# Attention and convolution block followed by a product-key expert layer

A Trainium2 kernel in raw Bass, and a series of changes to it. Each change is traced through the code, then its result is given.

Each engine runs its own instruction stream, and hand-placed semaphores order the streams. For each of four 128-token tiles, VectorE's `select` finds the top 16 key pairs per head with GpSimd's help in `by_expert`; TensorE transposes the result in `sel_T`, and `transposed` unpacks it into `selT`. `one_hots` then turns four tokens at a time into two one-hot halves of a slot of `one`, a ring of four (`OH`) of which slots 2 and 3 share bytes with `sc2`, and `token_gates` multiplies the halves into a PSUM bank that ScalarE copies out in `gates`. `one_r` tells TensorE that a slot is filled, and `gt_mm`, which TensorE starts at 4, tells the writer that a slot is free again. Matmuls of the expert layer's first product run between these steps, and later loops weigh the activations and form the second product.

## The inputs

The reference program's inputs, by name, type and shape:

~~~text
x: float32 [1, 512, 1024]
c: float32 [1, 1024]
w_mod: float32 [1, 1024, 6144]
b_mod: float32 [1, 6144]
w_in: float32 [1, 1024, 4616]
b_f: float32 [1, 8]
conv_w: float32 [1, 31, 512]
conv_b: float32 [1, 512]
conv_ln_g: float32 [1, 512]
conv_ln_b: float32 [1, 512]
w_attn_out: float32 [1, 512, 1024]
w_conv_out: float32 [1, 512, 1024]
w_out: float32 [1, 1024, 1024]
ln1_g: float32 [1, 1024]
ln1_b: float32 [1, 1024]
peer_wq: float32 [1, 1024, 1024]
peer_sub_keys: float32 [1, 2, 128, 64]
peer_u: float32 [1, 16384, 1024]
peer_v: float32 [1, 16384, 1024]
ln2_g: float32 [1, 1024]
ln2_b: float32 [1, 1024]
~~~

## The kernel

This version passes the check below. Parts that the changes do not touch are left out, as marked.

~~~python
from contextlib import ExitStack
import concourse.bass as bass
from concourse import mybir
F32 = mybir.dt.float32
F32R = mybir.dt.float32r
I32 = mybir.dt.int32
U32 = mybir.dt.uint32
ALU = mybir.AluOpType
ACT = mybir.ActivationFunctionType
AX = mybir.AxisListType.X
P = 128
D = 1024
T = 512
KD = D // P
TT = T // P
HEADS = 8
DH = 64
AW = HEADS * DH
AT = AW // P
CC = 512
CT = CC // P
TAPS = 31
PH = 8
NK = 128
TOPK = 16
MODT = 6 * D // P
EPS = 1e-5
ALPHA = 2.0 ** 0.25
NEG = -3.0e38
HALF = D // 2
Q0, K0, F0, V0, C0, G0 = 0, 4, 8, 9, 13, 21
Y0, O0, W0, NBLK = 37, 45, 53, 61
RAW = 4
SPL = 3
STREAM = [("mod", 0), ("mod", 8), ("mod", 1), ("mod", 9), ("w", 0), ("mod", 2), ("w", 1), ("mod", 10), ("w", 2)]
# ... lines 36 to 41 left out
AT_STREAM = {e: s for s, e in enumerate(STREAM)}
RECTS = [(0, 1, 16), (1, 1, 8), (2, 2, 5), (4, 4, 3), (8, 8, 1)]
NCAND = sum(na * nb for _, na, nb in RECTS)
CH = NK
GR = 8
LEAD = 16
TB = 64
NTB = T // TB
TOK = 4
NBT = P // TOK
OH = 4
PRE_T, PRE_G, FILL = 12, 4, 8
PER = PRE_T + PRE_G
PRE = TT * PER + FILL
PS = 8
VR = 4
def build(nc, x, cb, b_modc, w_modt, wblk, b_fc, conv_wc, conv_vec, keys_t, u_t, v_tab, rows, out):
    with ExitStack() as ctx:
        KB = 1024
        base = (nc.sbuf_base + 31) // 32 * 32
        def sb(name, shape, dt, kb):
            return nc.alloc_sbuf_tensor_at(name, shape, dt, offset=base + int(kb * KB))
        def sem(name):
            return ctx.enter_context(nc.semaphore(name))
        bank = [ctx.enter_context(nc.psum_tensor(f"bank{i}", [P, 512], F32)) for i in range(8)]
# ... lines 67 to 112 left out
        sc2 = sb("sc2", [P, 2 * PH, NK], F32, 112)
        one = [sb(f"one{i}", [P, 2, TOK, NK], F32, kb) for i, kb in enumerate((184, 188, 112, 116))]
        selT = sb("selT", [P, 3, P], F32, 199)
        outg = sb("outg", [P, TT, D], F32, 149)
        dg1 = sb("dg1", [P, KD, P], F32, 189)
# ... lines 118 to 128 left out
        ident = small("ident", [P, P], F32)
        iota = small("iota", [P, NK], F32)
        consts = small("consts", [P, P], F32)
        modc = small("modc", [P, MODT], F32)
# ... lines 133 to 155 left out
        gates_dram = nc.dram_tensor("gates_by_key", [NTB, P, NK, TB], F32, kind="Internal").ap()
        gel_dram = nc.dram_tensor("gelu_ahead", [PRE // 4, P, 4, T], F32, kind="Internal").ap()
        x1_dram = nc.dram_tensor("x_after_first", [TT, P, D], F32, kind="Internal").ap()
# ... lines 159 to 203 left out
        conv_mm = sem("conv_mm")
        conv_c = sem("conv_c")
        conv_q = sem("conv_q")
        conv_v = sem("conv_v")
        conv_s = sem("conv_s")
        conv_y = sem("conv_y")
        conv_a = sem("conv_a")
        part_hi = sem("part_hi")
        part_lo = sem("part_lo")
        y_free = sem("y_free")
        m_raw = sem("m_raw")
        g_dg = sem("g_dg")
        g_mm = sem("g_mm")
        g_row = sem("g_row")
        row_in = sem("row_in")
        x_again = sem("x_again")
        x1_in = sem("x1_in")
        o1_mm = sem("o1_mm")
        x1_r = sem("x1_r")
        x1_out = sem("x1_out")
        sc_mm = sem("sc_mm")
        sc_read = sem("sc_read")
        gate_sub = sem("gate_sub")
        gate_exp = sem("gate_exp")
        sel_r = sem("sel_r")
        selT_mm = sem("selT_mm")
        selT_sb = sem("selT_sb")
        eq_r = sem("eq_r")
        eqm_r = sem("eqm_r")
        one_r = sem("one_r")
        gt_mm = sem("gt_mm")
        gt_sb = sem("gt_sb")
        stage_out = [sem(f"stage_out{i}") for i in range(2)]
        gel_out = sem("gel_out")
        back_in = [sem(f"back_in{i}") for i in range(4)]
        u_in = [sem(f"u_in{i}") for i in range(RAW)]
        u_hi = sem("u_hi")
        u_lo = sem("u_lo")
        u_mm = sem("u_mm")
        gel_r = sem("gel_r")
        w_mul = sem("w_mul")
        w_hi = sem("w_hi")
        w_lo = sem("w_lo")
        v_in = [sem(f"v_in{i}") for i in range(VR)]
        v_hi = sem("v_hi")
        v_lo = sem("v_lo")
        v_mm = sem("v_mm")
        g_in = [sem(f"g_in{i}") for i in range(2)]
        pv_mm = sem("pv_mm")
        pv_add = sem("pv_add")
        fin_in = sem("fin_in")
        y_r = sem("y_r")
        y_out = sem("y_out")
        alone = sem("alone")
        class Chain:
            def __init__(self, eng, s):
                self.eng, self.s, self.n, self.turn = eng, s, 0, 0
            def link(self, ins):
                self.n += 1
                ins.then_inc(self.s, 1)
                self.eng.wait_ge(self.s, self.turn + self.n)
                if not isinstance(self.turn, int):
                    self.eng.sem_inc(alone, 1)
        def need(eng, s, value):
            if not isinstance(value, int) or value > 0:
                eng.wait_ge(s, value)
        def v_slot(n, last):
            if last and 8 <= n < 12:
                return vhi2[:, n - 8, :], vlo2[:, n - 8, :]
            return vhi[:, n % VR, :], vlo[:, n % VR, :]
        def v_before(n, last):
            if last and n >= 8:
                return n - 8 if n >= 12 else None
            return n - VR
        def w_parts(n):
            return (whi0, wlo0) if n == 0 else (whi[:, n % SPL, :], wlo[:, n % SPL, :])
        Y_BANK = (0, 2, 6, 4)
        TILES = list(range(V0)) + list(range(C0, Y0))
# ... lines 282 to 292 left out
        def tri(q):
            return P * q * (q + 1) // 2
        v_half = v_tab.rearrange("(c e) (h d) -> c h e d", e=P, h=2)
        NG = CH // GR
        FIRST = PRE // GR
        LOOP = (NG - 3 - FIRST) // 2
        assert GR * FIRST == PRE and FIRST + 2 * LOOP == NG - 3 and FIRST % 2 == 1
        def u_beside(g):
            return PRE <= GR * g + LEAD < CH
        block = ctx.enter_context(nc.Block())
        @block.sync
        def _(sp):
# ... lines 305 to 310 left out
            def stream(s):
                kind, n = STREAM[s]
                if s >= RAW:
                    sp.wait_ge(raw_free, s - RAW + 1)
                sp.dma_start(raw[:, s % RAW, :], w_modt[n] if kind == "mod" else wblk[n]).then_inc(raw_in[s % RAW], 16)
# ... lines 316 to 328 left out
            def load_u(c, slot):
                need(sp, u_lo, c - RAW + 1)
                src = u_t[c] if isinstance(c, int) else u_t[bass.ds(c, 1)].rearrange("o p d -> (o p) d")
                sp.dma_start(raw[:, slot, :], src).then_inc(u_in[slot], 16)
            def load_v(g, k, half):
                n, c = half * GR + k, GR * g + k
                need(sp, v_lo, 16 * g + n - VR + 1)
                src = v_half[c, half] if isinstance(c, int) else \
                    v_half[bass.ds(c, 1), half].rearrange("o e d -> (o e) d")
                sp.dma_start(vraw[:, n % VR, :], src).then_inc(v_in[n % VR], 16)
# ... lines 339 to 346 left out
            for c in range(PRE_T):
                load_u(c, c % RAW)
                if c % 4 == 3 and c > 3:
                    store_gel(c // 4 - 1, c // 4 - 1)
            with sp.Fori(0, TT - 1) as it:
                for i in range(PER // 4):
                    for j in range(4):
                        load_u(PER * it + (PRE_T + 4 * i + j), j)
                    store_gel(PER // 4 * it + (PRE_T // 4 + i - 1), (PRE_T // 4 + i - 1) % (PS // 4))
            for c in range(PRE - FILL - PRE_G, PRE):
                load_u(c, c % RAW)
# ... lines 358 to 372 left out
            for g in range(FIRST):
                group(g, u_beside(g))
            with sp.Fori(0, LOOP) as it:
                group(2 * it + FIRST, True)
                group(2 * it + (FIRST + 1), True)
            group(NG - 3, True)
            sp.wait_ge(x1_out, 16)
# ... lines 380 to 397 left out
            sp.wait_ge(y_out, 16 * (TT + 1))
        @block.gpsimd
        def _(pool):
            ch = Chain(pool, pch)
            ch.link(nc.gpsimd.memset(ident[:], 0.0))
            ch.link(nc.gpsimd.affine_select(out=ident[:], in_=ident[:], compare_op=ALU.not_equal, fill=1.0,
                                            base=0, pattern=[[-1, P]], channel_multiplier=1))
            nc.gpsimd.iota(iota[:], pattern=[[1, NK]], base=0, channel_multiplier=0,
                           allow_small_or_imprecise_dtypes=True)
            nc.gpsimd.memset(consts[:], 1.0 / CC)
            ch.link(nc.gpsimd.memset(hc[:, :, 0:TAPS - 1], 0.0))
            ch.link(nc.gpsimd.memset(qa[DH:DH + 2, :, :], 1.0))
            nc.gpsimd.memset(ka[DH:DH + 2, :, :], 1.0).then_inc(const_r, 1)
            pool.wait_ge(const_r, 1)
            pool.wait_ge(xa_r, 2)
            ch.link(nc.gpsimd.memset(mask[:], 0.0))
            nc.gpsimd.affine_select(out=mask[:], in_=mask[:], compare_op=ALU.is_ge, fill=NEG,
                                    base=T - P, pattern=[[-1, T]], channel_multiplier=1).then_inc(mask_r, 1)
            i = CT - 1
            pool.wait_ge(small_in, 64)
            pool.wait_ge(hc_r, CT)
            pool.wait_ge(aug_in, 16 * 2 * HEADS)
            ch.link(nc.gpsimd.tensor_scalar(conv[:, i, :], hc[:, i, 0:T], convw[:, i, 0:1], convv[:, 0, i:i + 1],
                                            ALU.mult, ALU.add))
            for k in range(1, TAPS):
                ch.link(nc.gpsimd.tensor_scalar(ptmp[:], hc[:, i, k:k + T], convw[:, i, k:k + 1], None, ALU.mult))
                ch.link(nc.gpsimd.tensor_tensor(conv[:, i, :], conv[:, i, :], ptmp[:], ALU.add))
            pool.nop().then_inc(conv_p, 1)
            pool.wait_ge(o_mm, HEADS)
            for t in range(TT):
                pool.dma_start(xres[:, t, :], x[t * P:(t + 1) * P, :]).then_inc(x_again, 16)
            for i in range(2):
                pool.dma_start(rows1[:, 1 + i, :], rows[i:i + 1].broadcast_to([P, D])).then_inc(row_in, 16)
            pool.wait_ge(blk_mm, O0)
            nc.gpsimd.memset(keys[:], 0.0).then_inc(const_r, 1)
            def gain_bias(dst, src, rows_of, t):
                ch.link(nc.gpsimd.tensor_tensor(src[:, t, :], src[:, t, :], rows_of[:, 1, :], ALU.mult))
                return nc.gpsimd.tensor_tensor(dst[:, t, :], src[:, t, :], rows_of[:, 2, :], ALU.add)
            pool.wait_ge(row_in, 32)
            for i, t in enumerate((3, 2)):
                pool.wait_ge(xa_r, 3 + i)
                gain_bias(xres, outg, rows1, t).then_inc(x1_p, 1)
            pool.wait_ge(x1_p, 2)
            pool.wait_ge(x1_r, 2)
            pool.dma_start(x1_dram.rearrange("t p d -> p t d"), xres[:]).then_inc(x1_out, 16)
            def by_expert(t):
                for h in range(PH):
                    pool.wait_ge(eq_r, 8 * t + (h + 1))
                    nc.gpsimd.tensor_tensor(eq[:, h % 2], eq[:, h % 2],
                                            ecand[:, h, :].unsqueeze(1).broadcast_to([P, TOPK, NCAND]),
                                            ALU.mult).then_inc(eqm_r, 1)
            by_expert(0)
            with pool.Fori(0, TT - 1) as it:
                by_expert(it + 1)
            for i in range(2):
                pool.wait_ge(stage_out[i], 16 * (NTB // 2 + 1))
            def load_g(pr, slot):
                need(pool, w_mul, 2 * pr - 2)
                src = gates_dram[:, :, bass.ds(2 * pr, 2), :].rearrange("b p i t -> p b i t")
                pool.dma_start(gring[:, slot], src).then_inc(g_in[slot], 16)
            for pr in range(PRE // 2):
                load_g(pr, pr % 2)
                pool.wait_ge(gel_out, 16 * (pr // 2 + 2))
                pool.dma_start(gback[:, pr % 4], gel_dram[pr // 2, :, 2 * (pr % 2):2 * (pr % 2) + 2, :]
                               ).then_inc(back_in[pr % 4], 16)
            with pool.Fori(PRE // 4, CH // 4) as it:
                load_g(2 * it, 0)
                load_g(2 * it + 1, 1)
            pool.wait_ge(fin_in, 32)
            for t in range(3):
                pool.wait_ge(xa_r, 6 + t + 1)
                nc.gpsimd.tensor_tensor(xfin[:, t, :], acc[:, t, :], rows2[:, 2, :], ALU.add).then_inc(y_p, 1)
        @block.scalar
        def _(act):
            ch = Chain(act, ach)
            def hi(n):
                s = AT_STREAM[("w", n)]
                act.wait_ge(raw_in[s % RAW], 16 * (s // RAW + 1))
                need(act, blk_mm, n - SPL + 1 if n > SPL else 0)
                nc.scalar.activation(w_parts(n)[0][:, :], raw[:, s % RAW, :], ACT.Copy).then_inc(blk_hi, 1)
            def root(done, ts=slice(0, TT)):
                act.wait_ge(var_r, done)
                nc.scalar.activation(sq[:, 1, ts], sq[:, 0, ts], ACT.Sqrt).then_inc(dev_r, 1)
            def modulated(sh, sc, first, biased):
                for kd in range(KD):
# ... lines 483 to 489 left out
            def scaled(dst, src, t):
                return nc.scalar.activation(dst[:, t, :], src[:, t, :], ACT.Identity, scale=sq[:, 2, t:t + 1],
                                            bias=sq[:, 3, t:t + 1])
# ... lines 493 to 503 left out
            for n in range(G0):
                if n > 1:
                    hi(n + 2)
                if n < F0:
                    act.wait_ge(blk_mm, n + 1)
                    dst = qa if n < K0 else ka
                    for r in range(2):
                        ins = nc.scalar.activation(dst[0:DH, 2 * (n % 4) + r, :],
                                                   bank[z_bank[n]][r * DH:(r + 1) * DH, :], ACT.Copy,
                                                   scale=DH ** -0.5 if n < K0 else 1.0)
                    ins.then_inc(z_act, 1)
                elif n == V0 + 1:
                    act.wait_ge(f_log, 1)
# ... lines 517 to 528 left out
            def exp_tile(h, q):
                act.wait_ge(nmax, 4 * h + q + 1)
                w = P * (q + 1)
                nc.scalar.activation(prob[:, tri(q):tri(q) + w], bank[4 + q % 2][:, 0:w], ACT.Exp,
                                     bias=att_s[:, 1, q:q + 1], accum_out=att_s[:, 2, q:q + 1]).then_inc(p_exp, 1)
            def probs_T(h, q):
                act.wait_ge(pT_mm, 4 * h + q + 1)
                nc.scalar.activation(probT[:, 0:q + 1, q * P:(q + 1) * P],
                                     bank[6 + q % 2][:, 0:P * (q + 1)].rearrange("p (k c) -> p k c", c=P),
                                     ACT.Copy).then_inc(pT_sb, 1)
            def head_out(h):
                act.wait_ge(o_mm, h + 1)
                nc.scalar.activation(attT[(h % 2) * DH:(h % 2 + 1) * DH, h // 2, :], bank[3][0:DH, :],
                                     ACT.Copy).then_inc(o_sb, 1)
            def gate_tile(n):
                act.wait_ge(blk_mm, n + 1)
                m = (n - G0) % KD
                nc.scalar.activation((ga if n < G0 + KD else gb)[:, m, :], bank[z_bank[n]][:, :],
                                     ACT.Sigmoid).then_inc(z_act, 1)
            def att_part(i):
                act.wait_ge(o_sb, 2 * i + 2)
                nc.scalar.activation(att_hi[:, i, :], attT[:, i, :], ACT.Copy).then_inc(part_hi, 1)
# ... lines 551 to 608 left out
            def part_u(c, slot):
                act.wait_ge(u_in[slot % RAW], 16 * (c // RAW + 1) if isinstance(c, int) else 4 * c + 16 - 4 * (slot % RAW))
                need(act, u_mm, c - 1)
                nc.scalar.activation(whi[:, slot % 2, :], raw[:, slot % RAW, :], ACT.Copy).then_inc(u_hi, 1)
            def gelu(c, slot, buf=gel):
                act.wait_ge(u_mm, c + 1)
                if buf is gel:
                    act.wait_ge(w_mul, c - LEAD + 1)
                nc.scalar.activation(buf[:, slot, :], bank[slot % 2][:, :], ACT.Gelu_apprx_tanh).then_inc(gel_r, 1)
# ... lines 618 to 624 left out
            def gates(t, b):
                s, t0 = b // (TB // TOK), b % (TB // TOK) * TOK
                if t0 == 0:
                    act.wait_ge(stage_out[s], 16 * t + 16)
                act.wait_ge(gt_mm, NBT * t + (b + 1 + OH))
                nc.scalar.activation(stage[:, s, :, t0:t0 + TOK].rearrange("p i t -> p t i"),
                                     bank[2 + b % 2][:, :].rearrange("p (t i) -> p t i", t=TOK),
                                     ACT.Copy).then_inc(gt_sb, 1)
                if t0 == TB - TOK:
                    act.wait_ge(gt_sb, NBT * t + (b + 1 + 2))
                    dst = gates_dram[2 * t + s] if isinstance(t, int) else \
                        gates_dram[bass.ds(2 * t + s, 1)].rearrange("o p i t -> (o p) i t")
# ... lines 637 to 643 left out
            def laying(t, c0, p0):
                for b in range(NBT):
                    if b % 8 == 1:
                        ahead(c0 + b // 8, p0 + b // 8)
                    gates(t, b)
# ... lines 649 to 652 left out
            selecting(0, 0, 0)
            with act.Fori(0, TT - 1) as it:
                selecting(it + 1, PER * it + PRE_T, PRE_T)
                laying(it, PER * it + 2 * PRE_T, 2 * PRE_T)
            laying(TT - 1, PRE - FILL - PRE_G, PRE - FILL - PRE_G)
            def part_w(c, k):
                act.wait_ge(w_mul, c + 1)
                nc.scalar.activation(eh[:, k, :], wf[:, k % 2, :], ACT.Copy).then_inc(w_hi, 1)
            def part_v(g, n, last=False):
                act.wait_ge(v_in[n % VR], 16 * (4 * g + n // VR + 1))
                before = v_before(n, last)
                if before is not None:
                    need(act, v_mm, 16 * g + before + 1)
                hi_slot, _ = v_slot(n, last)
# ... lines 667 to 700 left out
            for g in range(FIRST):
                group(g, g % 2, u_beside(g), u_beside(g + 1))
            with act.Fori(0, LOOP) as it:
                group(2 * it + FIRST, 1, True, True)
                group(2 * it + (FIRST + 1), 0, True, True)
            group(NG - 3, 1, True, False)
            group(NG - 2, 0, False, False)
# ... lines 708 to 715 left out
        def _(dve):
# ... lines 717 to 719 left out
            def until(n):
                while done[0] <= AT_STREAM[("w", n)]:
                    entry()
# ... lines 723 to 736 left out
            def bn(src, t, i):
                return nc.vector.bn_stats(stats[:, t, i, :], src[:, t, i * HALF:(i + 1) * HALF])
            def scales(last, roots, between=lambda: None, shift=True, ts=slice(0, TT), meanwhile=None):
                link(last)
                between()
                for t in range(ts.start, ts.stop):
                    last = nc.vector.bn_aggr(mv[:, t, :], stats[:, t, :, :].rearrange("p a b -> p (a b)"))
                link(last)
                nc.vector.tensor_scalar(sq[:, 0, ts], mv[:, ts, 1], EPS, None, ALU.add).then_inc(var_r, 1)
                if meanwhile is not None:
                    link(meanwhile())
# ... lines 748 to 757 left out
            def scaled(dst, src, t):
                return nc.vector.tensor_scalar(dst[:, t, :], src[:, t, :], mv[:, t, 0:1], sq[:, 2, t:t + 1],
                                               ALU.subtract, ALU.mult)
            def centred(dst, src, rows_of, t):
                return nc.vector.scalar_tensor_tensor(out=dst[:, t, :], in0=src[:, t, :], scalar=mv[:, t, 0:1],
                                                      in1=rows_of[:, 1, :], op0=ALU.subtract, op1=ALU.mult)
            def finished(dst, src, rows_of, t, cut=slice(0, D)):
                return nc.vector.scalar_tensor_tensor(out=dst[:, t, cut], in0=src[:, t, cut],
                                                      scalar=sq[:, 2, t:t + 1], in1=rows_of[:, 2, cut],
                                                      op0=ALU.mult, op1=ALU.add)
            def low_part(kd, before):
                dve.wait_ge(a_hi, before + kd + 1)
                nc.vector.tensor_tensor(act_lo[:, kd, :], uraw[:, kd, :], act_hi[:, kd, :].bitcast(F32),
                                        ALU.subtract).then_inc(a_lo, 1)
            def bias(m, n, one):
                link(nc.vector.tensor_tensor(modc[:, m:m + n], modc[:, m:m + n], bmod[:, m:m + n], ALU.add))
                if one:
                    link(nc.vector.tensor_scalar(modc[:, m:m + n], modc[:, m:m + n], 1.0, None, ALU.add))
# ... lines 776 to 797 left out
            for n in range(G0):
# ... lines 799 to 806 left out
                elif n == V0 + 2:
# ... lines 808 to 810 left out
                    link(nc.vector.tensor_tensor_scan(frow[:, 0, :], frow[:, 1, :], frow[:, 2, :], 0.0,
                                                      ALU.mult, ALU.add))
                    nc.vector.tensor_scalar(frow[:, 1, :], frow[:, 0, :], -1.0, None, ALU.mult).then_inc(f_ready, 1)
                elif n == C0 - 1:
                    dve.wait_ge(v_mm1, 1)
# ... lines 816 to 825 left out
            def score_max(h, q):
                dve.wait_ge(s_mm, 4 * h + q + 1)
                w = P * (q + 1)
                link(nc.vector.tensor_tensor_reduce(out=bank[4 + q % 2][:, 0:w], in0=bank[4 + q % 2][:, 0:w],
                                                    in1=mask[:, T - w:T], scale=1.0, scalar=NEG,
                                                    op0=ALU.add, op1=ALU.max, accum_out=att_s[:, 0, q:q + 1]))
                nc.vector.tensor_scalar(att_s[:, 1, q:q + 1], att_s[:, 0, q:q + 1], -1.0, None,
                                        ALU.mult).then_inc(nmax, 1)
            def prob_norm(h, q):
# ... lines 835 to 837 left out
                nc.vector.tensor_scalar(prob[:, tri(q):tri(q) + w], prob[:, tri(q):tri(q) + w], att_s[:, 3, q:q + 1],
                                        None, ALU.mult).then_inc(p_norm, 1)
            DC = CT - 1
            taps = [(k, i) for k in range(TAPS) for i in range(DC)]
# ... lines 842 to 851 left out
            def att_part(i):
                dve.wait_ge(part_hi, i + 1)
                nc.vector.tensor_tensor(att_lo[:, i, :], attT[:, i, :], att_hi[:, i, :].bitcast(F32),
                                        ALU.subtract).then_inc(part_lo, 1)
# ... lines 856 to 858 left out
            for h in range(HEADS):
# ... lines 860 to 866 left out
                score_max(h, 3)
                for j in range(2 * h * share, min((2 * h + 1) * share, len(taps))):
                    tap(j)
                prob_norm(h, 2)
                prob_norm(h, 3)
                until(n + 3)
                for j in range((2 * h + 1) * share, min((2 * h + 2) * share, len(taps))):
                    tap(j)
                if h > 4:
                    att_part(h - 5)
            def diagonals(dst, m0):
                for m in range(KD):
                    last = nc.vector.tensor_scalar(dst[:, m, :], ident[:], modc[:, m0 + m:m0 + m + 1], None, ALU.mult)
                last.then_inc(g_dg, 1)
            att_part(AT - 1)
# ... lines 882 to 895 left out
            dve.wait_ge(conv_mm, 2)
            nc.vector.tensor_scalar(rbc[:, 0, :], bank[5][:, :], EPS, None, ALU.add).then_inc(conv_v, 1)
            merge(1, ga, Y0 + 1)
            dve.wait_ge(conv_s, 1)
# ... lines 900 to 945 left out
            def plus_x(t, half):
                cut = slice(half * HALF, (half + 1) * HALF)
                return nc.vector.scalar_tensor_tensor(out=xres[:, t, cut], in0=xres[:, t, cut], scalar=ALPHA,
                                                      in1=outg[:, t, cut], op0=ALU.mult, op1=ALU.add)
# ... lines 950 to 994 left out
            def low_u(c, slot):
                dve.wait_ge(u_hi, c + 1)
                nc.vector.tensor_tensor(wlo[:, slot % 2, :], raw[:, slot % RAW, :],
                                        whi[:, slot % 2, :].bitcast(F32), ALU.subtract).then_inc(u_lo, 1)
            def best(lists, top, idx, spare, between, free=None):
                for o, v in zip(top, lists):
                    last = nc.vector.max(o[:, 0:8], v)
# ... lines 1002 to 1008 left out
                link(last)
                if free is not None:
                    nc.vector.nop().then_inc(free, 1)
                between()
# ... lines 1013 to 1020 left out
            def select(t, c0, p0):
                split = [0]
                def ahead():
                    if split[0] < PRE_T:
                        split[0] += 1
                        low_u(c0 + split[0], (p0 + split[0]) % PS)
                ahead()
                dve.wait_ge(sc_mm, t + 1)
                dve.sem_inc(alone, 1)
                best([bank[4 + h // 2][:, (h % 2) * 256 + s * NK:(h % 2) * 256 + (s + 1) * NK] for h, s in both],
                     [sv[:, h, s, :] for h, s in both], [si[:, h, s, :] for h, s in both],
                     [sc2[:, 2 * h + s, :] for h, s in both], ahead, sc_read)
                ahead()
                link(nc.vector.tensor_copy(sif[:], si[:]))
                link(nc.vector.tensor_scalar(sif[:, :, 0, :], sif[:, :, 0, :], float(NK), None, ALU.mult))
                for src, dst in ((sv, cand), (sif, ecand)):
                    off = 0
                    for a, na, nb in RECTS:
                        shape = [P, PH, na, nb]
                        last = nc.vector.tensor_tensor(
                            dst[:, :, off:off + na * nb].rearrange("p h (a b) -> p h a b", b=nb),
                            src[:, :, 0, a:a + na].unsqueeze(3).broadcast_to(shape),
                            src[:, :, 1, 0:nb].unsqueeze(2).broadcast_to(shape), ALU.add)
                        off += na * nb
                link(last)
                best([cand[:, h, :] for h in heads], [cv[:, h, :] for h in heads],
                     [pos[:, h, :] for h in heads], [cand2[:, h, :] for h in heads],
                     lambda: split[0] < 6 and ahead())
                ahead()
                nc.vector.tensor_copy(posf[:], pos[:])
                link(nc.vector.tensor_copy(gsum[:, 1, :], cv[:, :, 0]))
                nc.vector.tensor_tensor(cv[:], cv[:], gsum[:, 1, :].unsqueeze(2).broadcast_to([P, PH, TOPK]),
                                        ALU.subtract).then_inc(gate_sub, 1)
                def compare(h):
                    shape = [P, TOPK, NCAND]
                    nc.vector.tensor_tensor(eq[:, h % 2], posf[:, h, :].unsqueeze(2).broadcast_to(shape),
                                            iota[:, 0:NCAND].unsqueeze(1).broadcast_to(shape),
                                            ALU.is_equal).then_inc(eq_r, 1)
                compare(0)
                compare(1)
                for h in heads:
                    if h % 2 == 1:
                        ahead()
                    dve.wait_ge(eqm_r, 8 * t + (h + 1))
                    link(nc.vector.tensor_reduce(sel[:, 0, h, :], eq[:, h % 2], AX, ALU.add))
                    if h + 2 < PH:
                        compare(h + 2)
                dve.wait_ge(gate_exp, t + 1)
                link(nc.vector.tensor_reduce(gsum[:, 0, :], sel[:, 1, :, :], AX, ALU.add))
                link(nc.vector.reciprocal(gsum[:, 1, :], gsum[:, 0, :]))
                nc.vector.tensor_tensor(sel[:, 1, :, :], sel[:, 1, :, :],
                                        gsum[:, 1, :].unsqueeze(2).broadcast_to([P, PH, TOPK]),
                                        ALU.mult).then_inc(sel_r, 1)
                while split[0] < PRE_T:
                    ahead()
            def transposed(t):
                dve.wait_ge(selT_mm, t + 1)
                nc.vector.tensor_copy(selT[:, 2, :], bank[2][:, P:2 * P])
                link(nc.vector.tensor_copy(selI[:, 0, :], bank[2][:, 0:P]))
                link(nc.vector.tensor_scalar(selI[:, 1, :], selI[:, 0, :], NK - 1, None, ALU.bitwise_and))
                link(nc.vector.tensor_scalar(selI[:, 0, :], selI[:, 0, :], NK.bit_length() - 1, None,
                                             ALU.logical_shift_right))
                link(nc.vector.tensor_copy(selT[:, 0:2, :], selI[:]))
                nc.vector.nop().then_inc(selT_sb, 1)
            def one_hots(t, c0, p0):
                for b in range(NBT):
                    if b % 8 == 6:
                        low_u(c0 + (b // 8 + 1), (p0 + b // 8 + 1) % PS)
                    dve.wait_ge(gt_mm, NBT * t + (b + 1))
                    row = one[b % OH]
                    for j in range(TOK):
                        k = b * TOK + j
                        nc.vector.tensor_scalar(row[:, 0, j, :], iota[:], selT[:, 1, k:k + 1], None, ALU.is_equal)
                        ins = nc.vector.tensor_scalar(row[:, 1, j, :], iota[:], selT[:, 0, k:k + 1],
                                                      selT[:, 2, k:k + 1], ALU.is_equal, ALU.mult)
                    ins.then_inc(one_r, 1)
            low_u(0, 0)
            n0 = ch.n
            select(0, 0, 0)
            transposed(0)
            per = ch.n - n0
            with dve.Fori(0, TT - 1) as it:
                ch.turn = it * per
                select(it + 1, PER * it + PRE_T, PRE_T)
                one_hots(it, PER * it + 2 * PRE_T, 2 * PRE_T)
                transposed(it + 1)
            ch.turn = 0
            ch.n = n0 + TT * per
            one_hots(TT - 1, PRE - FILL - PRE_G, PRE - FILL - PRE_G)
            def weigh(g, k, slot):
                c = GR * g + k
                if isinstance(c, int) and c < PRE:
                    dve.wait_ge(back_in[c // 2 % 4], 16 * (c // 8 + 1))
                    src = gback[:, c // 2 % 4, c % 2, :]
                else:
                    dve.wait_ge(gel_r, c + 1)
                    src = gel[:, slot, :]
                s = (k // 2) % 2
                dve.wait_ge(g_in[s], 16 * (2 * g + k // 4 + 1))
                need(dve, v_mm, 16 * g + k - 7)
                need(dve, w_lo, c - 1)
                nc.vector.tensor_tensor(wf[:, k % 2, :].rearrange("p (b t) -> p b t", t=TB),
                                        src.rearrange("p (b t) -> p b t", t=TB),
                                        gring[:, s, :, k % 2, :], ALU.mult).then_inc(w_mul, 1)
            def low_w(g, k):
                dve.wait_ge(w_hi, GR * g + k + 1)
                nc.vector.tensor_tensor(el[:, k, :], wf[:, k % 2, :], eh[:, k, :].bitcast(F32),
                                        ALU.subtract).then_inc(w_lo, 1)
            def low_v(g, n, last=False):
                dve.wait_ge(v_hi, 16 * g + n + 1)
                hi_slot, lo_slot = v_slot(n, last)
                nc.vector.tensor_tensor(lo_slot, vraw[:, n % VR, :], hi_slot.bitcast(F32),
                                        ALU.subtract).then_inc(v_lo, 1)
            def wait_sum(g, half, t):
                if t < TT - 1 or (isinstance(g, int) and g == NG - 1 and half == 1):
                    dve.wait_ge(pv_mm, 6 * g + 3 * half + t + 1)
                else:
                    dve.wait_ge(v_mm, 16 * g + GR * half + GR)
# ... lines 1139 to 1153 left out
            def last_gated(t, half):
                cut = slice(half * HALF, (half + 1) * HALF)
                wait_sum(NG - 1, half, t)
                nc.vector.tensor_tensor(acc[:, t, cut], bank[2 + t][:, :], rows2[:, 0, cut],
                                        ALU.mult).then_inc(pv_add, 1)
            def last_sum(t, half):
                cut = slice(half * HALF, (half + 1) * HALF)
                dve.wait_ge(pv_add, 8 * (NG - 1) + 4 * half + t + 1)
                link(nc.vector.tensor_tensor(xfin[:, t, cut], xfin[:, t, cut], acc[:, t, cut], ALU.add))
                return bn(xfin, t, half)
# ... lines 1164 to 1221 left out
            for g in range(FIRST):
                group(g, g % 2, u_beside(g), u_beside(g + 1), (True, "second", False)[min(g, 2)])
            with dve.Fori(0, LOOP) as it:
                group(2 * it + FIRST, 1, True, True)
                group(2 * it + (FIRST + 1), 0, True, True)
            group(NG - 3, 1, True, False)
            group(NG - 2, 0, False, False)
# ... lines 1229 to 1237 left out
        def _(pe):
            mm = nc.tensor.matmul
            def three(o, wh, wl, mh, ml, start, stop):
                mm(o, wh, mh, start=start, stop=False)
                mm(o, wh, ml, start=False, stop=False)
                return mm(o, wl, mh, start=False, stop=stop)
# ... lines 1244 to 1258 left out
            def low_ready(n):
                pe.wait_ge(raw_free, AT_STREAM[("w", n)] + 1)
# ... lines 1261 to 1267 left out
            def side_by_side(n, count, before, banks_read):
                low_ready(n)
                pe.wait_ge(u_raw, banks_read)
                for kd in range(KD):
                    pe.wait_ge(a_lo, before + kd + 1)
                    for i in range(count):
# ... lines 1274 to 1279 left out
                        if kd == KD - 1:
                            last.then_inc(blk_mm, 1)
            def rows_block(n, b, o0, blocks=1, tile_done=None):
                for i in range(blocks):
                    low_ready(n + i)
                for t in range(TT):
                    for kk in range(2 * blocks):
# ... lines 1287 to 1290 left out
                        last = three(bank[o0 + t][:, :], act_hi[:, kd, c], act_lo[:, kd, c],
                                     whi[:, s, w], wlo[:, s, w], kd == 0, kd == KD - 1)
                    if t < TT - 1 and tile_done is not None:
                        last.then_inc(tile_done, 1)
                last.then_inc(blk_mm, blocks)
# ... lines 1296 to 1307 left out
            def scores(h, q):
                need(pe, p_exp, 4 * h + q - 1)
                w = P * (q + 1)
                mm(bank[4 + q % 2][:, 0:w], qa[:, h, q * P:(q + 1) * P], ka[:, h, 0:w],
                   start=True, stop=True).then_inc(s_mm, 1)
# ... lines 1313 to 1382 left out
            for half in range(2):
                for b in range(4):
                    if half == 0:
                        pe.wait_ge(a_lo, KD + 2 * b + 2)
                    if half == 0 or b < 2:
                        rows_block(O0 + 4 * half + b, b, 4 * half, 1, o1_mm if b == 3 else None)
                    elif b == 2:
                        rows_block(O0 + 4 * half + b, b, 4 * half, 2, o1_mm)
# ... lines 1391 to 1398 left out
                pe.wait_ge(z_act, len(by_act) + h - 1)
                tile(W0 + h, bank[h % 2][:, :])
            pe.wait_ge(small_in, 96)
            pe.wait_ge(z_act, len(by_act) + PH)
            def first_product(c, slot, kds=range(KD)):
                if kds[0] == 0:
                    pe.wait_ge(u_lo, c + 1)
                    need(pe, gel_r, c - 1)
                for kd in kds:
                    w = slice(kd * P, (kd + 1) * P)
                    last = three(bank[slot % 2][:, :], whi[:, slot % 2, w], wlo[:, slot % 2, w],
                                 act_hi[:, kd, :], act_lo[:, kd, :], kd == 0, kd == KD - 1)
                if kds[-1] == KD - 1:
                    last.then_inc(u_mm, 1)
            def retrieval_scores(t):
                need(pe, sc_read, t)
                for h in range(PH):
                    last = mm(bank[4 + h // 2][:, (h % 2) * 256:(h % 2 + 1) * 256], qT[:, h, t * P:(t + 1) * P],
                              keys[:], start=True, stop=True)
                last.then_inc(sc_mm, 1)
            def sel_T(t):
                pe.wait_ge(sel_r, t + 1)
                pe.wait_ge(gt_sb, NBT * t + 2)
                for r in range(2):
                    last = nc.tensor.transpose(bank[2][:, r * P:(r + 1) * P],
                                               sel[:, r, :, :].rearrange("p h k -> p (h k)"), ident[:])
                last.then_inc(selT_mm, 1)
            def token_gates(t, b):
                n = NBT * t + b
                pe.wait_ge(one_r, n + 1)
                pe.wait_ge(gt_sb, n + 1)
                if b == 0:
                    pe.wait_ge(selT_sb, t + 1)
                row = one[b % OH]
                for j in range(TOK):
                    last = mm(bank[2 + b % 2][:, j * NK:(j + 1) * NK], row[:, 0, j, :], row[:, 1, j, :],
                              start=True, stop=True)
                last.then_inc(gt_mm, 1)
            def selecting(t, c0, p0):
                for j in range(PRE_T):
                    first_product(c0 + j, (p0 + j) % PS)
                    if j == PRE_T // 2 - 1 and t + 1 < TT:
                        retrieval_scores(t + 1)
            def laying(t, c0, p0):
                if t == TT - 1:
                    first_product(c0, p0 % PS, range(KD // 2))
                for b in range(NBT):
                    token_gates(t, b)
                    if t == TT - 1 and b < 8:
                        if b % 4 == 3:
                            first_product(c0, p0 % PS, range(b // 4 * 2 + 4, b // 4 * 2 + 6))
                    elif b % 2 == 1:
                        first_product(c0 + b // 8, (p0 + b // 8) % PS, range(b % 8 - 1, b % 8 + 1))
            pe.sem_inc(gt_mm, OH)
            retrieval_scores(0)
            selecting(0, 0, 0)
            sel_T(0)
            for t in range(TT - 1):
                c0 = PRE_T + PER * t
                selecting(t + 1, c0, c0)
                laying(t, c0 + PRE_T, c0 + PRE_T)
                sel_T(t + 1)
            laying(TT - 1, PRE - FILL - PRE_G, PRE - FILL - PRE_G)
            for c in range(PRE - FILL, PRE):
                first_product(c, c % PS)
            pe.wait_ge(gt_sb, T // TOK + 2)
            def second_product(g, k, half):
                n = half * GR + k
# ... lines 1467 to 1487 left out
            for g in range(FIRST):
                group(g, u_beside(g))
            with pe.Fori(0, LOOP) as it:
                group(2 * it + FIRST, True)
                group(2 * it + (FIRST + 1), True)
            group(NG - 3, True)
            group(NG - 2, False)
            group(NG - 1, False, True)
            g = NG - 1
            for t in range(TT):
                c = slice(t * P, (t + 1) * P)
                need(pe, pv_add, 8 * g + 4 + t - 3)
                for k in range(GR):
                    if t == 0:
                        pe.wait_ge(v_lo, 16 * g + GR + k + 1)
                    h, l = v_slot(GR + k, True)
                    ins = three(bank[2 + t][:, :], eh[:, k, c], el[:, k, c], h, l, k == 0, k == GR - 1)
                ins.then_inc(pv_mm, 1)
def kernel(**inputs):
    import numpy as np
    import concourse.bacc as _bacc
    from concourse import mybir as _mybir
    from concourse.bass_utils import run_bass_kernel_spmd as _run
    a = {k: np.asarray(v) for k, v in inputs.items()}
    def tiles(w):
        return w.reshape(KD, P, -1, P).transpose(2, 1, 0, 3).reshape(-1, P, D)
    def branch(w):
        return w.reshape(AT, P, 4, 2, P).transpose(2, 1, 3, 0, 4).reshape(4, P, D)
# ... lines 1516 to 1526 left out
    arrays = {
# ... lines 1528 to 1531 left out
        "wblk": wblk,
        "b_fc": a["b_f"][0][:, None],
        "conv_wc": a["conv_w"][0].reshape(TAPS, CT, P).transpose(2, 1, 0),
        "conv_vec": np.stack([a["conv_b"][0], a["conv_ln_g"][0], a["conv_ln_b"][0]]).reshape(3, CT, P).transpose(2, 0, 1),
# ... lines 1536 to 1542 left out
    for name, arr in arrays.items():
        arr = np.ascontiguousarray(arr)
        feeds[f"in_{name}_dram"] = arr
        args.append(nc.dram_tensor(f"in_{name}_dram", arr.shape, _mybir.dt.from_np(arr.dtype), kind="ExternalInput").ap())
    args.append(nc.dram_tensor("out_0_dram", (T, D), F32, kind="ExternalOutput").ap())
# ... lines 1548 to 1551 left out
~~~

## The check

Each version is built for the chip and then run in the instruction-level simulator with its race detector on. The run must end, and the outputs must be finite and agree with the reference within bounds. A version can fail by a data race (a PSUM bank conflict among them), a semaphore race, a deadlock, NaN or inf, wrong values, a read of memory that it has not written, or a refusal by the build. The simulator fills memory that was never written with NaN and refuses most reads of bytes that still belong to an earlier tile.

## Change 1, to the kernel above

~~~diff
--- before.py
+++ after.py
@@ -1090,7 +1090,6 @@
                     row = one[b % OH]
                     for j in range(TOK):
                         k = b * TOK + j
-                        nc.vector.tensor_scalar(row[:, 0, j, :], iota[:], selT[:, 1, k:k + 1], None, ALU.is_equal)
                         ins = nc.vector.tensor_scalar(row[:, 1, j, :], iota[:], selT[:, 0, k:k + 1],
                                                       selT[:, 2, k:k + 1], ALU.is_equal, ALU.mult)
                     ins.then_inc(one_r, 1)
~~~

The change removes from one_hots the tensor_scalar that writes row[:, 0, j, :] from selT[:, 1, k:k + 1], leaving only the write of row[:, 1, j, :] before the increment of one_r. Two things are to be checked: whether every row[:, 0, j, :] that token_gates reads is written for its token by some instruction, and whether one_r still signals that both halves of one[b % OH] are ready.

`token_gates` passes both halves of a slot to each matmul: `mm(bank[2 + b % 2][:, j * NK:(j + 1) * NK], row[:, 0, j, :], row[:, 1, j, :], ...)`. Index 0 has to be the one-hot of `selT[:, 1, k:k + 1]`, which `transposed` makes anew for every tile, so it must be filled for each of the 128 tokens. The removed line did that. The body of `one_hots` now holds one write per token, at index 1, from `selT[:, 0, ...]` and `selT[:, 2, ...]`. The first 2 KB of each 4 KB slot are left as they were; in `one[2]` and `one[3]` those are bytes of `sc2`.

`one_r` still rises once per group, on the last of the remaining four compares, and reaches `n + 1` for every `n`. It therefore reports a slot of which only half was filled. `token_gates(0, 0)` passes its waits and its first matmul takes `row[:, 0, 0, :]` of `one[0]` as an operand. Those bytes were never written as part of `one[0]`: the simulator refuses the read where they still belong to an earlier tile.

Verdict: it reads memory that it has not written, or goes out of bounds.

Result: the version read memory that it had not written, or went out of bounds.

~~~text
RuntimeError: Attempt to read data for sbuf tensor one0_96 (id: 53) accessed memory that's potentially conflicting with
  - cand_129 (line 63, 
~~~

## Change 2, to the kernel above

~~~diff
--- before.py
+++ after.py
@@ -231,6 +231,7 @@
         eq_r = sem("eq_r")
         eqm_r = sem("eqm_r")
         one_r = sem("one_r")
+        onem_r = sem("onem_r")
         gt_mm = sem("gt_mm")
         gt_sb = sem("gt_sb")
         stage_out = [sem(f"stage_out{i}") for i in range(2)]
@@ -446,9 +447,20 @@
                     nc.gpsimd.tensor_tensor(eq[:, h % 2], eq[:, h % 2],
                                             ecand[:, h, :].unsqueeze(1).broadcast_to([P, TOPK, NCAND]),
                                             ALU.mult).then_inc(eqm_r, 1)
+            def low_index(t):
+                pool.wait_ge(selT_sb, t + 1)
+                pool.wait_ge(eqm_r, 8 * min(t + 2, TT))
+                for b in range(NBT):
+                    pool.wait_ge(gt_mm, NBT * t + (b + 1))
+                    for j in range(TOK):
+                        ins = nc.gpsimd.tensor_scalar(one[b % OH][:, 0, j, :], iota[:],
+                                                      selT[:, 1, b * TOK + j:b * TOK + j + 1], None, ALU.is_equal)
+                    ins.then_inc(onem_r, 1)
             by_expert(0)
-            with pool.Fori(0, TT - 1) as it:
+            for it in range(TT - 1):
                 by_expert(it + 1)
+                low_index(it)
+            low_index(TT - 1)
             for i in range(2):
                 pool.wait_ge(stage_out[i], 16 * (NTB // 2 + 1))
             def load_g(pr, slot):
@@ -1090,7 +1102,6 @@
                     row = one[b % OH]
                     for j in range(TOK):
                         k = b * TOK + j
-                        nc.vector.tensor_scalar(row[:, 0, j, :], iota[:], selT[:, 1, k:k + 1], None, ALU.is_equal)
                         ins = nc.vector.tensor_scalar(row[:, 1, j, :], iota[:], selT[:, 0, k:k + 1],
                                                       selT[:, 2, k:k + 1], ALU.is_equal, ALU.mult)
                     ins.then_inc(one_r, 1)
@@ -1426,6 +1437,7 @@
             def token_gates(t, b):
                 n = NBT * t + b
                 pe.wait_ge(one_r, n + 1)
+                pe.wait_ge(onem_r, n + 1)
                 pe.wait_ge(gt_sb, n + 1)
                 if b == 0:
                     pe.wait_ge(selT_sb, t + 1)
~~~

The change moves the compare that fills row[:, 0, j, :] from one_hots to a GpSimd function, low_index, signalled by onem_r, and unrolls the GpSimd loop around by_expert. Two things are to be checked: whether low_index writes one[2] and one[3] only after select has finished with sc2 there, and whether transposed rewrites selT only after low_index has read the previous tile's values.

`sc2` covers 112 to 120 KB, the bytes of `one[2]` and `one[3]`. `select(t + 1)` uses it as the spare of its first `best`, before `compare(0)`. Each `compare` raises `eq_r`, `by_expert(t + 1)` waits for that count per head, and its multiply raises `eqm_r`. `low_index(t)` waits for `8 * min(t + 2, TT)`: 16, 24, 32 and 32. So all eight heads of `select(t + 1)` are past `sc2` before a slot is written; for tile 3 no later `select` exists. The second `best`, which reads `cand`, also ends before `compare(0)`, so the same wait covers it.

`low_index(t)` reads `selT[:, 1, ...]` after `selT_sb` reaches `t + 1`, and raises `onem_r` 32 times per tile. `token_gates(t, 31)` waits for `onem_r` at 32t + 32. TensorE issues `sel_T(t + 1)` after `laying(t)`, and `transposed(t + 1)` waits for its `selT_mm`, so `selT` changes only after the last read. `select(t + 2)` follows that wait on VectorE, which keeps its `sc2` writes behind `low_index(t)` too. Slot reuse stays covered: `gt_mm`, preset to 4, admits group n once group n - 4 has been multiplied.

Verdict: it passes the check.

Result: the version passed the check.

## Change 3, on top of change 2

~~~diff
--- before.py
+++ after.py
@@ -1114,6 +1114,7 @@
                 ch.turn = it * per
                 select(it + 1, PER * it + PRE_T, PRE_T)
                 one_hots(it, PER * it + 2 * PRE_T, 2 * PRE_T)
+                dve.wait_ge(onem_r, NBT * it + NBT)
                 transposed(it + 1)
             ch.turn = 0
             ch.n = n0 + TT * per
~~~

The change adds a VectorE wait for onem_r to reach NBT * it + NBT between one_hots and transposed(it + 1) in the loop. Two things are to be checked: whether low_index(it) can bring onem_r to that count without anything that VectorE does after the wait, and whether the count covers every low_index read of selT before transposed(it + 1) overwrites it.

`low_index(it)` raises `onem_r` 32 times, so the counts awaited at `it` = 0, 1, 2 are 32, 64 and 96. It needs `selT_sb` at `it + 1` from `transposed(it)`, `eqm_r` at 8 * (it + 2), which `select(it + 1)` feeds through `by_expert(it + 1)`, and `gt_mm` up to 32 * it + 32. With the preset of 4, that last count asks for `token_gates` through group 27, whose `one_r` comes from `one_hots(it)`. VectorE issues all of these before the wait. The wait also adds no new demand: `transposed(it + 1)` opens by waiting for `selT_mm` at `it + 2`, and TensorE reaches that `sel_T` only after `token_gates(it, 31)` has waited for `onem_r` at the same 32 * it + 32.

Each group reads four columns of `selT[:, 1, :]` and signals on the fourth compare; 32 groups cover all 128. The GpSimd page of the Trainium skill says that a core starts an instruction after finishing its share of the one before, and that completion needs all eight cores. The full count therefore stands for every read, and `transposed(it + 1)` overwrites `selT` after it.

Verdict: it passes the check.

Result: the version passed the check.
